# A change to a kernel

A Trainium2 kernel in raw Bass. Each change is traced through the code before it is run; then its result is given, and at the end why.

## The inputs

From the reference program:

~~~python
D_MODEL = 1024
BATCH = 1
SEQ = 512
DEPTH = 1
CTX_LEN = 256
GRID_W = 64
N_MOD = 6
ADA_SCALE = 0.5
LN_EPS = 1e-5
DN_ALPHA = (2 * DEPTH) ** 0.25
DN_BETA = (8 * DEPTH) ** -0.25
SSD_HEADS = 8
SSD_HEAD_DIM = 64
SSD_INNER = SSD_HEADS * SSD_HEAD_DIM
SSD_GROUPS = 2
SSD_STATE = 128
SSD_CONV = 3
SSD_CHUNK = 128
SSD_XBC = SSD_INNER + 2 * SSD_GROUPS * SSD_STATE
RWKV_HEADS = 4
RWKV_HEAD_DIM = 64
RWKV_WIDTH = RWKV_HEADS * RWKV_HEAD_DIM
RWKV_DECAY_LORA = 64
RWKV_ICLR_LORA = 64
RWKV_GATE_LORA = 128
RWKV_COLS = 3 * RWKV_WIDTH + 2 * RWKV_DECAY_LORA + 2 * RWKV_ICLR_LORA + RWKV_GATE_LORA
RWKV_LNX_EPS = 64e-5
GLA_HEADS = 4
GLA_KEY_DIM = 32
GLA_VAL_DIM = 64
GLA_K_WIDTH = GLA_HEADS * GLA_KEY_DIM
GLA_V_WIDTH = GLA_HEADS * GLA_VAL_DIM
GLA_GATE_LORA = 16
GLA_GATE_NORMALIZER = 16.0
GLA_CHUNK = 16
MIX_WIDTH = SSD_INNER + RWKV_WIDTH + GLA_V_WIDTH
N_EXPERTS = 64
TOP_K = 8
N_GROUPS = 8
TOPK_GROUPS = 4
EXPERT_DIM = 256
SHARED_DIM = 256
ROUTED_SCALE = 2.5
def setup_inputs(seed=0):
    out = dict(first_inputs(seed))
    for name, value in second_inputs(seed + 1).items():
        if name != "x":
            out[name + "_2"] = value
    return out
def setup_inputs(seed=0):
    import zlib
    import numpy as np
    out = dict(_drawn_inputs(seed))
    spreads = {}
    factors = {'ssd_conv_b': 3.512,
     'ssd_d': 3.195,
     'rwkv_w2': 3.695,
     'rwkv_a0': 6.4,
     'rwkv_kk': 2.67,
     'rwkv_lnx_w': 3.084,
     'rwkv_lnx_b': 4.662,
     'gla_norm_w': 2.88,
     'g_subln_2': 3.53,
     'g_ffn_2': 2.874,
     'g_final_2': 2.796}
    for name, (base, spread) in spreads.items():
        noise = np.random.default_rng([zlib.crc32(name.encode()), seed]).standard_normal(out[name].shape)
        drawn = base * np.exp(spread * noise) if base else spread * noise
        out[name] = jnp.asarray(drawn.astype(out[name].dtype))
    for name, factor in factors.items():
        out[name] = (out[name] * factor).astype(out[name].dtype)
    return out
~~~

## The kernel

This version passes the check below. Parts that the changes do not touch are left out, as marked.

~~~python
import numpy as np
import concourse.bass as bass
from concourse import mybir
from contextlib import ExitStack
F32 = mybir.dt.float32
I32 = mybir.dt.int32
ALU = mybir.AluOpType
ACT = mybir.ActivationFunctionType
AX = mybir.AxisListType
D = 1024
NIN = 3504
E05 = float(np.exp(-0.5))
ALPHA = float(2 ** 0.25)
def _const_mats():
    i = np.arange(128)
    s, t = i[:, None], i[None, :]
    m = {}
    for d in range(2):
        le = (s <= t) if d == 0 else (s >= t)
        lt = (s < t) if d == 0 else (s > t)
        gt = (s > t) if d == 0 else (s < t)
        b64 = s // 64 == t // 64
# ... lines 23 to 41 left out
    m["bd"] = s // 32 == np.arange(256)[None, :] // 64
    m["sw64"] = (s // 64 == t // 64) & ((s % 64 + 32) % 64 == t % 64)
    m["sw32"] = (s // 32 == t // 32) & ((s % 32 + 16) % 32 == t % 32)
    r0 = np.zeros((128, 128))
    r0[0] = 1
    m["row0"] = r0
    out, at, parts = {}, 0, []
# ... lines 49 to 54 left out
def _rope_tables():
    out = []
    for dim in (64, 32):
        half = dim // 2
        inv = 10000.0 ** (-np.arange(0, dim, 2, dtype=np.float32) / np.float32(dim))
        ang = np.arange(512, dtype=np.float32)[:, None] * inv.astype(np.float32)[None, :]
        c, s = np.cos(ang).T, np.sin(ang).T
        p = np.arange(128) % dim
        out.append(c[p % half])
        out.append(np.where((p < half)[:, None], -s[p % half], s[p % half]))
    return np.ascontiguousarray(np.stack(out, 1).astype(np.float32))
COLS = [("conv_w", 24), ("conv_b", 8), ("mu", 36), ("a0", 4), ("kk", 2), ("ka", 2), ("rk", 2),
        ("lnw", 2), ("lnb", 2), ("c", 8), ("cc", 8), ("g_mix", 16), ("g_ffn", 16), ("g_sub", 2),
        ("gla_w", 2), ("ssd_w", 4)]
ROWS = [("dtb", 16), ("alog", 16), ("ssd_d", 8), ("w0", 512), ("gb", 256), ("ln1w", 1024), ("ln1b", 1024),
        ("ln2w", 1024), ("ln2b", 1024), ("rb", 64), ("gfin", 1024), ("lam", 512)]
def _offsets(items):
    o, at = {}, 0
    for n, w in items:
        o[n] = (at, w)
        at += w
    return o, at
CO, CN = _offsets(COLS)
RO, RN = _offsets(ROWS)
class Queues:
    def __init__(self, nc, ctx):
        self.nc, self.ctx = nc, ctx
        self.q = {e: [] for e in ("pe", "act", "dve", "pool", "sp")}
        self.sem = {e: ctx.enter_context(nc.semaphore("s_" + e)) for e in ("pe", "act", "dve", "pool")}
        self.n = {e: 0 for e in self.sem}
        self.seen = {e: {} for e in self.q}
        self.dsem = [ctx.enter_context(nc.semaphore(f"s_dma{i}")) for i in range(48)]
        self.dn = [0] * 48
        self.dnext = 0
    def wait(self, e, *toks):
        for t in toks:
            if t is None:
                continue
            if isinstance(t, list):
                self.wait(e, *t)
                continue
            name, s, v = t
            if self.seen[e].get(name, 0) >= v:
                continue
            self.seen[e][name] = v
            self.q[e].append(lambda eng, s=s, v=v: eng.wait_ge(s, v))
    def op(self, e, fn, *toks, chain=None):
        self.wait(e, *toks)
        if (e != "pe" if chain is None else chain) and self.n[e]:
            self.wait(e, (e, self.sem[e], self.n[e]))
        self.n[e] += 1
        s = self.sem[e]
        self.q[e].append(lambda eng: fn(eng).then_inc(s, 1))
        return (e, s, self.n[e])
    def last(self, e):
        return (e, self.sem[e], self.n[e]) if self.n[e] else None
    def all(self):
        return [self.last(e) for e in self.sem]
    def dma(self, e, fn, *toks):
        i = self.dnext
        self.dnext = (i + 1) % 48
        s = self.dsem[i]
        if self.dn[i]:
            self.wait(e, (f"d{i}", s, self.dn[i]))
        self.wait(e, *toks)
        self.dn[i] += 16
        self.q[e].append(lambda eng: fn(eng).then_inc(s, 16))
        return (f"d{i}", s, self.dn[i])
    def barrier(self, engines=("pe", "act", "dve", "pool")):
        toks = self.all()
        for e in engines:
            self.wait(e, *toks)
    def emit(self):
        block = self.ctx.enter_context(self.nc.Block())
        for e, deco in (("sp", block.sync), ("act", block.scalar), ("dve", block.vector),
                        ("pool", block.gpsimd), ("pe", block.tensor)):
            lst = self.q[e]
            def body(eng, lst=lst):
                for f in lst:
                    f(eng)
            deco(body)
def run(*gens):
    gens = list(gens)
    while gens:
        for g in list(gens):
            try:
                next(g)
            except StopIteration:
                gens.remove(g)
class Ring:
    def __init__(self, K, buf, size):
        self.K, self.buf, self.size, self.pos, self.live = K, buf, size, 0, []
    def take(self, n):
        if self.pos + n > self.size:
            self.pos = 0
        a, b = self.pos, self.pos + n
        self.pos = b
        over = [x for x in self.live if x[0] < b and a < x[1]]
        self.live = [x for x in self.live if not (x[0] < b and a < x[1])]
        ent = [a, b, None]
        self.live.append(ent)
        for x in over:
            assert x[2] is not None, "ring slot still in use"
        return ent, self.buf[:, a:b], [x[2] for x in over]
    def load(self, srcs, n):
        ent, ap, over = self.take(n)
        toks = []
        for o, w, a, src in srcs:
            dst = ap[:, o:o + w]
            if a:
                dst = dst.rearrange("p (a b) -> p a b", a=a)
            toks.append(self.K.dma("sp", lambda e, dst=dst, src=src: e.dma_start(dst, src), over))
        return ent, ap, toks
def build(nc, A, out, DBG=None):
    ctx = ExitStack()
    with ctx:
        _program(nc, ctx, A, out, DBG)
def _program(nc, ctx, A, out, DBG):
    K = Queues(nc, ctx)
    op = K.op
    cmap, _ = _const_mats()
    def sb(name, shape, dt=F32, c=ctx):
        return c.enter_context(nc.sbuf_tensor(name, shape, dt))
    banks = [ctx.enter_context(nc.psum_tensor(f"ps{i}", [128, 512], F32)) for i in range(8)]
    free = [(b, None) for b in banks]
    def bank():
        b, tok = free.pop(0)
        K.wait("pe", tok)
        return b
    def give(b, *toks):
        free.append((b, list(toks)))
    def mm(o, l, r, *toks, start=True, stop=True, after=False):
        return op("pe", lambda e: e.matmul(o, l, r, start=start, stop=stop), *toks, chain=after)
    def tr(o, i, idn, *toks):
        return op("pe", lambda e: e.transpose(o, i, idn), *toks)
    def tt(o, a, b, alu, *toks, e="dve"):
        return op(e, lambda g: g.tensor_tensor(o, a, b, alu), *toks)
    def ts(o, a, s1, s2, o1, o2, *toks, e="dve"):
        if s2 is None:
            return op(e, lambda g: g.tensor_scalar(o, a, s1, None, o1), *toks)
        return op(e, lambda g: g.tensor_scalar(o, a, s1, s2, o1, o2), *toks)
    def stt(o, a, s, b, o1, o2, *toks):
        return op("dve", lambda g: g.scalar_tensor_tensor(out=o, in0=a, scalar=s, in1=b, op0=o1, op1=o2), *toks)
    def act(o, i, f, *toks, bias=None, scale=1.0, accum=None):
        kw = {"scale": scale}
        if bias is not None:
            kw["bias"] = bias
        if accum is not None:
            kw["accum_out"] = accum
        return op("act", lambda g: g.activation(o, i, f, **kw), *toks)
    def copy(o, i, *toks, e="dve"):
        if e == "act":
            return act(o, i, ACT.Copy, *toks)
        return op(e, lambda g: g.tensor_copy(o, i), *toks)
    def memset(o, v, *toks, e="pool"):
        return op(e, lambda g: g.memset(o, v), *toks)
    def recip(o, i, *toks):
        return op("dve", lambda g: g.reciprocal(o, i), *toks)
    def max8(o, i, *toks):
        return op("dve", lambda g: g.max(o, i), *toks)
    def strike(o, m, i, *toks):
        return op("dve", lambda g: g.match_replace(out=o, in_to_replace=m, in_values=i, imm_value=-3e38), *toks)
    def red(o, i, alu, *toks):
        return op("dve", lambda g: g.tensor_reduce(o, i, AX.X, alu), *toks)
    def dump(name, ap, *toks):
        if DBG is None or name not in DBG:
            return
        K.wait("sp", K.all())
        t = K.dma("sp", lambda e: e.dma_start(DBG[name], ap))
        for e in ("pe", "act", "dve", "pool"):
            K.wait(e, t)
    def bc(ap, n):
        return ap.unsqueeze(2).to_broadcast([ap.shape[0], ap.shape[1], n])
    def bcm(ap, n):
        return ap.unsqueeze(1).to_broadcast([ap.shape[0], n, ap.shape[1]])
    csb = sb("csb", [128, A["cst"].shape[1]])
    col = sb("col", [128, CN])
    xt = sb("xt", [128, 4, D])
    RS = 12288
    ringbuf = sb("ring", [128, RS])
    ring = Ring(K, ringbuf, RS)
# ... lines 236 to 238 left out
    def C(name):
        a, w = cmap[name]
        return csb[:, a:a + w]
    def cc(name, j=0, n=1):
        a = CO[name][0] + j
        return col[:, a:a + n]
    ident = C("ident")
    def rowload(dst, name, *toks, e="sp", j=0, n=None):
        a, w = RO[name]
        n = n or w
        src = A["rows"][:, a + j:a + j + n].partition_broadcast(128) if False else A["rows"][0:1, a + j:a + j + n].to_broadcast([128, n])
        return K.dma(e, lambda g: g.dma_start(dst, src), *toks)
    for e in ("pe", "dve", "act", "pool"):
        K.wait(e, t_cst, t_col)
    eps5 = sb("eps5", [128, 4])
    t_eps = memset(eps5[:, 0:1], 1e-5)
    memset(eps5[:, 1:2], 64e-5)
    memset(eps5[:, 2:3], 1e-6)
    t_eps = memset(eps5[:, 3:4], 1.0)
    K.wait("act", t_eps)
    EPS5, EPS64, EPS6, ONE = (eps5[:, j:j + 1] for j in range(4))
    stt6 = sb("stt6", [128, 2, 6])
    mv = sb("mv", [128, 2])
    rstd = sb("rstd", [128, 2])
    def ln_stats(src, *toks):
        for j in range(2):
            op("dve", lambda g, j=j: g.bn_stats(stt6[:, j, :], src[:, j * 512:(j + 1) * 512]), *toks)
        t = op("dve", lambda g: g.bn_aggr(mv[:, :], stt6[:, :, :]))
        t = act(rstd[:, 1:2], mv[:, 1:2], ACT.Sqrt, t, bias=EPS5)
        return recip(rstd[:, 0:1], rstd[:, 1:2], t)
    uT = sb("uT", [128, 8, 768])
    ym = uT[:, :, :].rearrange("p k t -> p (k t)")[:, 0:4096].rearrange("p (k t) -> p k t", k=8)
    modc = sb("modc", [128, 4, 8, 2])
    scv = sb("scv", [128, 8, 2])
    sig = sb("sigc", [128, 16])
    act(sig[:, 0:16], cc("c", 0, 16), ACT.Sigmoid)
    t = tt(sig[:, 0:16], sig[:, 0:16], cc("c", 0, 16), ALU.mult, K.last("act"))
    t_sc = copy(scv[:, :, :], sig[:, 0:16].rearrange("p (b k) -> p k b", b=2))
    def ada(sec, mrow, brow, g12=None):
        tb = K.dma("sp", lambda e: e.dma_start(brow[0:1, :], A["ada_b"][0:1, sec * D:(sec + 1) * D]), K.last("pe"))
        for h in range(2):
            w = sec * D + h * 512
            ent, wap, tk = ring.load([(0, 4096, 8, A["ada_w"][:, w:w + 512].rearrange("(k p) n -> p k n", p=128))], 4096)
            wv = wap.rearrange("p (k n) -> p k n", k=8)
            b = bank()
            mm(b[0:2, :], C("ones")[0:1, 0:2], brow[0:1, h * 512:(h + 1) * 512], tb, tk, t_sc, start=True, stop=False)
            for k in range(8):
                t = mm(b[0:2, :], scv[:, k, :], wv[:, k, :], start=False, stop=(k == 7))
            ent[2] = t
            t = act(mrow[0:2, h * 512:(h + 1) * 512], b[0:2, :], ACT.Copy, t, K.last("pe"))
            give(b, t)
            yield
        slot = {0: 0, 1: 1, 3: 2, 4: 3}.get(sec)
        if slot is not None:
            b = bank()
            for k in range(8):
                t = tr(b[:, 2 * k:2 * k + 2], mrow[0:2, k * 128:(k + 1) * 128], ident[0:2, 0:2], t)
            yield
            t = ts(modc[:, slot, :, :].rearrange("p k b -> p (k b)"), b[:, 0:16], 1.0 if slot in (1, 3) else 0.0, None, ALU.add, None, t)
            give(b, t)
        else:
            for h in range(2):
                b = bank()
                t = mm(b[:, :], C("row0")[0:2, :], mrow[0:2, h * 512:(h + 1) * 512], t)
                t2 = act(g12[:, 0 if sec == 2 else 1, h * 512:(h + 1) * 512], b[:, :], ACT.Copy, t)
                give(b, t2)
        yield
    with ExitStack() as s0:
# ... lines 307 to 324 left out
    xn = sb("xn", [128, 2, D], c=uctx)
    t_ctx = K.dma("sp", lambda e: e.dma_start(ctxt[:, :, :], A["ctx"].rearrange("(b p) d -> p b d", p=128)), K.all())
    t_mod = K.last("dve")
    xnt = [None, None]
    for b6 in range(6):
        src = ctxt[:, b6, :] if b6 < 2 else xt[:, b6 - 2, :]
        ln_stats(src, t_x, t_ctx)
        ts(xn[:, b6 % 2, :], src, mv[:, 0:1], rstd[:, 0:1], ALU.subtract, ALU.mult, xnt[b6 % 2])
        tn = K.last("dve")
        s = 1 if b6 < 2 else 0
        for hf in range(2):
# ... lines 336 to 354 left out
    def wload(c0, n):
        ent, wap, tk = ring.load([(0, 8 * n, 8, A["w_in"][:, c0:c0 + n].rearrange("(k p) n -> p k n", p=128))], 8 * n)
        return ent, wap.rearrange("p (k n) -> p k n", k=8), tk
    def proj_tok(wv, lo, n, b6, tk):
        b = bank()
        for k in range(8):
            t = mm(b[:, 0:n], uT[:, k, b6 * 128:(b6 + 1) * 128], wv[:, k, lo:lo + n], t_u, tk, start=(k == 0), stop=(k == 7))
        return b, t
    def proj_ch(wv, lo, n, tk, ctxtoo=True):
        b = bank()
        for k in range(8):
            t = mm(b[0:n, :], wv[:, k, lo:lo + n], uT[:, k, 256:768], t_u, tk, start=(k == 0), stop=(k == 7))
        b2 = None
        if ctxtoo:
            b2 = bank()
            for k in range(8):
                t = mm(b2[0:n, 0:256], wv[:, k, lo:lo + n], uT[:, k, 0:256], start=(k == 0), stop=(k == 7))
        return b, b2, t
    ent, wv, tk = wload(1536, 16)
# ... lines 374 to 377 left out
    ent[2] = K.last("pe")
# ... lines 379 to 381 left out
    act(sp1, sp1, ACT.Exp, scale=-1.0)
    t = act(sp1, sp1, ACT.Ln, bias=ONE)
    t_dt = stt(dtf, dtf, 0.0, sp1, ALU.max, ALU.add, t)
    ent, wv, tk = wload(0, 512)
# ... lines 386 to 389 left out
    ent[2] = K.last("pe")
    ent, wv, tk = wload(3248, 256)
# ... lines 392 to 395 left out
    ent[2] = K.last("pe")
    ent, wv, tk = wload(2832, 384)
# ... lines 398 to 401 left out
    b, b2, t = proj_ch(wv, 0, 128, tk)
    t1 = copy(gkT[:, 256:768], b[:, :], t, e="act")
    t2 = copy(gkT[:, 0:256], b2[:, 0:256], t, e="act")
    give(b, t1)
    give(b2, t2)
    ent[2] = K.last("pe")
    ent, wv, tk = wload(2704, 128)
    b, _, t = proj_ch(wv, 0, 128, tk, False)
    t1 = act(gqT[:, :], b[:, :], ACT.Copy, t, scale=32 ** -0.5)
    give(b, t1)
    ent[2] = t
    ent, wv, tk = wload(3216, 32)
    b, b2, t = proj_ch(wv, 0, 32, tk)
    t1 = copy(gdT[:, 256:768], b[0:32, :], t, e="act")
    t2 = copy(gdT[:, 0:256], b2[0:32, 0:256], t, e="act")
    give(b, t1)
    give(b2, t2)
    ent[2] = t
# ... lines 420 to 428 left out
        ent, wv, tk = wload(c0, w)
# ... lines 430 to 461 left out
        ent[2] = K.last("pe")
# ... lines 463 to 467 left out
    FW = [0, 1, 2, 3, 4, 5]
    BW = [1, 0, 5, 4, 3, 2]
    ORD = (FW, BW)
# ... lines 471 to 476 left out
    big, scr, over = ring.take(8704)
# ... lines 478 to 502 left out
        t1 = act(xst[:, u, :], b[:, :], ACT.Copy, t, K.last("dve"))
# ... lines 504 to 507 left out
        t2 = act(btk[:, u, :], b[:, 0:256], ACT.Copy, t)
# ... lines 509 to 572 left out
    seen = set()
# ... lines 574 to 604 left out
    big, scr, over = ring.take(8704)
# ... lines 606 to 618 left out
    t1 = K.dma("sp", lambda e: e.dma_start(gux[:, :], A["gux"]), K.all())
    t2 = K.dma("sp", lambda e: e.dma_start(gbr[:, :], A["rows"][0:1, RO["gb"][0]:RO["gb"][0] + 256]), K.all())
# ... lines 621 to 631 left out
    act(gf, gf, ACT.Exp, scale=-1.0)
# ... lines 633 to 635 left out
    def gla_unit(d, b6, first, s_in):
# ... lines 637 to 643 left out
        t3 = ts(cq[:, :], b[:, 0:128], 640.0, -640.0, ALU.min, ALU.max, t, K.last("act"))
        pe0 = K.last("pe")
        t2 = act(eq[:, 3, :], b[:, 384:512], ACT.Exp, t, pe0, K.last("dve"), scale=1.0 / 16)
# ... lines 647 to 657 left out
        S = Sg[:, d, :, :]
# ... lines 659 to 701 left out
    seen = set()
# ... lines 703 to 753 left out
        for lo, n_ in ((0, 512), (512, 256)):
# ... lines 755 to 761 left out
        for lo, n_ in ((0, 512), (512, 256)):
# ... lines 763 to 780 left out
    big, scr, over = ring.take(8192)
# ... lines 782 to 785 left out
    OPC = scr[:, 4096:5120].rearrange("p (a q t) -> p a q t", a=4, q=2)
    OPT = scr[:, 5120:6144].rearrange("p (a c) -> p a c", a=4)
    BV = sb("BV", [128, 256], c=s4)
    U0 = sb("U0", [128, 256], c=s4)
    TK = sb("TK", [128, 2, 128], c=s4)
    SA = sb("SA", [128, 256], c=s4)
    Hr = sb("Hr", [128, 2, 2, 64], c=s4)
    memset(Hr[:, :, :, :], 0.0, e="dve")
    def v4(x):
        return x.rearrange("p (h t) -> p h t", h=4)
    def hp(h):
        return slice(64 * (h % 2), 64 * (h % 2) + 64), h // 2
    def rw_unit(d, b6, first):
# ... lines 799 to 832 left out
        t_t = t
        def prod(i, j, msk, dst):
            b = bank()
            for h in (0, 2, 1, 3):
                ps_, q = hp(h)
                t = mm(b[:, h * 128:(h + 1) * 128], OPC[ps_, i, q, :], OPC[ps_, j, q, :], t_c, after=h == 1)
            t = tt(dst[:, :, :], v4(b[:, :]), bcm(C(msk), 4), ALU.mult, t)
            give(b, t)
            return t
# ... lines 842 to 915 left out
    seen = set()
# ... lines 917 to 925 left out
    t5 = tmp[:, 0:512]
    t6 = tmp2[:, 0:512]
    X = slice(256, 768)
# ... lines 929 to 956 left out
    K.barrier()
    s3.close()
    m1.close()
    g12 = sb("g12", [128, 2, D])
    with ExitStack() as s0:
        mrow = sb("mrow2", [2, D], c=s0)
        brow = sb("brow2", [1, D], c=s0)
        for s in (2, 3, 4, 5):
            run(ada(s, mrow, brow, g12))
        K.barrier()
    m2 = ExitStack()
    hT = sb("hT", [128, 8, 512], c=m2)
    fac = sb("fac", [128, 4, D], c=m2)
    wtok = sb("wtok", [128, 4, 64], c=m2)
    m3 = ExitStack()
    lnr = sb("lnr", [128, 4, D], c=m3)
    xn = sb("xn2", [128, 2, D], c=m3)
    rwt = sb("rwt", [128, 8, 64], c=m3)
    rb = sb("rb", [128, 64], c=m3)
    sel = sb("sel", [128, 64], c=m3)
    sco = sb("sco", [128, 64], c=m3)
    m8 = sb("m8", [128, 8, 8], c=m3)
    gs = sb("gs", [128, 32], c=m3)
    K.wait("sp", K.all())
    tl = [rowload(lnr[:, 0, :], "ln1w"), rowload(lnr[:, 1, :], "ln1b"),
          K.dma("sp", lambda e: e.dma_start(rwt[:, :, :], A["router_w"].rearrange("(k p) n -> p k n", p=128))),
          rowload(rb[:, :], "rb")]
    def out_proj(W, i, src, dst_fn):
        pass
    ents = []
    for hf in range(2):
        ent, wap, tk = ring.load([(0, 4096, 8, A["w_out"][:, hf * 512:(hf + 1) * 512].rearrange("(k p) n -> p k n", p=128))], 4096)
        wv = wap.rearrange("p (k n) -> p k n", k=8)
# ... lines 990 to 998 left out
        ent[2] = K.last("pe")
    def layer_norm(x, w, bb, *toks):
        ln_stats(x, *toks)
        ts(x, x, mv[:, 0:1], rstd[:, 0:1], ALU.subtract, ALU.mult)
        tt(x, x, w, ALU.mult, *toks)
        return tt(x, x, bb, ALU.add)
    xnt = [None, None]
    for i in range(4):
        layer_norm(xt[:, i, :], lnr[:, 0, :], lnr[:, 1, :], *tl)
        ln_stats(xt[:, i, :])
        tn = ts(xn[:, i % 2, :], xt[:, i, :], mv[:, 0:1], rstd[:, 0:1], ALU.subtract, ALU.mult, xnt[i % 2])
        for hf in range(2):
            b = bank()
            for k in range(4):
                t = tr(b[:, k * 128:(k + 1) * 128], xn[:, i % 2, (hf * 4 + k) * 128:(hf * 4 + k + 1) * 128], ident, tn)
            xnt[i % 2] = t
            for k in range(4):
                kk = hf * 4 + k
                t2 = act(hT[:, kk, i * 128:(i + 1) * 128], b[:, k * 128:(k + 1) * 128], ACT.Identity, t,
                         bias=modc[:, 2, kk, 0:1], scale=modc[:, 3, kk, 0:1])
            give(b, t2)
    t_h = K.last("act")
    dump("x1", xt[:, :, :])
    dump("hT", hT[:, :, :])
    for i in range(4):
# ... lines 1024 to 1037 left out
        tt(s3_, s3_, bc(gs[:, 24:32], 8), ALU.add)
        max8(gs[:, 8:16], sel[:, :])
        strike(sel[:, :], gs[:, 8:16], sel[:, :])
        ts(sel[:, :], sel[:, :], -2e38, None, ALU.is_lt, None)
        tt(sel[:, :], sel[:, :], sco[:, :], ALU.mult)
        red(gs[:, 0:1], sel[:, :], ALU.add)
        recip(gs[:, 1:2], gs[:, 0:1])
        ts(wtok[:, i, :], sel[:, :], gs[:, 1:2], 2.5, ALU.mult, ALU.mult)
    dump("wtok", wtok[:, :, :])
    K.barrier()
    m3.close()
    m4 = ExitStack()
    hid = sb("hid", [128, 2, 2, 512], c=m4)
    gsl = sb("gsl", [128, 2, 512], c=m4)
    hrel = [None, None]
    gi = 0
    for e in range(65):
        src = A["ew"][e] if e < 64 else A["sw"]
        ent, wap, tk = ring.load([(0, 6144, 0, src)], 6144)
        w1 = wap[:, 0:2048].rearrange("p (k n) -> p k n", k=8)
        w3 = wap[:, 2048:4096].rearrange("p (k n) -> p k n", k=8)
        w2 = wap[:, 4096:6144].rearrange("p (k n) -> p k n", k=2)
        H = hid[:, e % 2, :, :]
        for f in range(2):
            b = bank()
            for k in range(8):
                t = mm(b[:, :], w1[:, k, f * 128:(f + 1) * 128], hT[:, k, :], tk, t_h, start=(k == 0), stop=(k == 7))
            b2 = bank()
            for k in range(8):
                t2 = mm(b2[:, :], w3[:, k, f * 128:(f + 1) * 128], hT[:, k, :], start=(k == 0), stop=(k == 7))
            g = gsl[:, gi % 2, :]
            t = act(g, b[:, :], ACT.Silu, t, hrel[gi % 2])
            give(b, t)
            t = tt(H[:, f, :], g, b2[:, :], ALU.mult, t, t2)
            hrel[gi % 2] = t
            give(b2, t)
            gi += 1
        t_h2 = t
        for i in range(4):
            for n_ in range(2):
                b = bank()
                for f in range(2):
                    t = mm(b[:, :], H[:, f, i * 128:(i + 1) * 128], w2[:, f, n_ * 512:(n_ + 1) * 512], t_h2, start=(f == 0), stop=(f == 1))
                o = fac[:, i, n_ * 512:(n_ + 1) * 512]
                if e == 0:
                    t = ts(o, b[:, :], wtok[:, i, 0:1], None, ALU.mult, None, t)
                elif e < 64:
                    t = stt(o, b[:, :], wtok[:, i, e:e + 1], o, ALU.mult, ALU.add, t)
                else:
                    t = tt(o, b[:, :], o, ALU.add, t)
                give(b, t)
        ent[2] = K.last("pe")
    dump("fac", fac[:, :, :])
    K.barrier()
    m4.close()
# ... lines 1093 to 1102 left out
    m2.close()
    m6 = ExitStack()
    hT = sb("hT2", [128, 8, 512], c=m6)
    xn = sb("xn3", [128, D], c=m6)
    rope = sb("rope", [128, 4, 512], c=m6)
    t_rope = K.dma("sp", lambda e: e.dma_start(rope[:, :, :], A["rope"]), K.all())
    lamr = sb("lamr", [128, 512], c=m6)
    lms = sb("lms", [128, 8], c=m6)
# ... lines 1111 to 1122 left out
        tt(lms[:, 6 + l:7 + l], lms[:, 5:6], lms[:, 4:5], ALU.subtract, K.last("act"))
        ts(lms[:, 6 + l:7 + l], lms[:, 6 + l:7 + l], -li, None, ALU.add, None)
    def rms_rows(x, *toks):
        act(xn[:, :], x, ACT.Square, K.last("dve"), K.last("pe"), *toks, accum=mv[:, 0:1])
        act(rstd[:, 1:2], mv[:, 0:1], ACT.Sqrt, bias=EPS6, scale=1.0 / D)
        return recip(rstd[:, 0:1], rstd[:, 1:2], K.last("act"))
    def rms_T(gname, l):
        for i in range(4):
            rms_rows(xt[:, i, :])
            tn = ts(xn[:, :], xt[:, i, :], rstd[:, 0:1], None, ALU.mult, None, K.last("pe"))
            for hf in range(2):
                b = bank()
                for k in range(4):
                    t = tr(b[:, k * 128:(k + 1) * 128], xn[:, (hf * 4 + k) * 128:(hf * 4 + k + 1) * 128], ident, tn)
                for k in range(4):
                    kk = hf * 4 + k
                    t2 = act(hT[:, kk, i * 128:(i + 1) * 128], b[:, k * 128:(k + 1) * 128], ACT.Copy, t,
                             scale=cc(gname, l * 8 + kk))
                give(b, t2)
        return K.last("act")
    for l in range(2):
        t_h = rms_T("g_mix", l)
# ... lines 1145 to 1151 left out
        W2 = A["w_in_2"][l]
        def wl2(c0, n_):
            ent, wap, tk = ring.load([(0, 8 * n_, 8, W2[:, c0:c0 + n_].rearrange("(k p) n -> p k n", p=128))], 8 * n_)
            return ent, wap.rearrange("p (k n) -> p k n", k=8), tk
        rr = [None, None]
        n_ = 0
# ... lines 1158 to 1187 left out
        ent, wv, tk = wl2(3456, 8)
# ... lines 1189 to 1194 left out
        ent[2] = K.last("pe")
# ... lines 1196 to 1198 left out
        big, scr, over = ring.take(2048)
        for e in ("dve", "act", "pool"):
            K.wait(e, over)
        P = scr[:, 0:1024].rearrange("p (a b) -> p a b", a=2)
        PT = scr[:, 1024:2048].rearrange("p (a b c) -> p a b c", a=2, b=4)
        m8b = sb(f"m8b{l}", [128, 8], c=at)
        st = sb(f"st{l}", [128, 16], c=at)
        K.barrier()
        pn = 0
        def softmax(b, ns, bias, slot, k, *toks):
            p_ = P[:, slot, 0:ns]
            t = stt(p_, b[:, 0:ns], 0.125, bias, ALU.mult, ALU.add, *toks)
            give(b, t)
            red(st[:, k:k + 1], p_, ALU.max)
            t = ts(st[:, k:k + 1], st[:, k:k + 1], -1.0, None, ALU.mult, None)
            t = act(p_, p_, ACT.Exp, t, bias=st[:, k:k + 1], accum=st[:, k + 1:k + 2])
            return recip(st[:, k + 2:k + 3], st[:, k + 1:k + 2], t)
        for i in range(4):
            qs = slice(i * 128, (i + 1) * 128)
            ns = 128 * (i + 1)
            S_, W_, B_ = sc[:, 0:ns], wk[:, 0:ns], bi[:, 0:ns]
# ... lines 1220 to 1296 left out
        for hf in range(2):
# ... lines 1298 to 1313 left out
        gsl = sb(f"gsl{l}", [128, 2, 512], c=ff)
        t_h = rms_T("g_ffn", l)
# ... lines 1316 to 1336 left out
        for hf in range(2):
# ... lines 1338 to 1356 left out
    for i in range(4):
        rms_rows(xt[:, i, :])
        t = stt(xt[:, i, :], xt[:, i, :], rstd[:, 0:1], gfr, ALU.mult, ALU.mult, t_gf)
        t_o = K.dma("sp", lambda e, i=i: e.dma_start(od[:, i, :], xt[:, i, :]), t)
        K.wait("sp", t_o)
    for i in range(48):
        if K.dn[i]:
            K.wait("sp", (f"d{i}", K.dsem[i], K.dn[i]))
    m6.close()
    K.emit()
def _layout(I):
    a = {k: np.asarray(v) for k, v in I.items()}
    def colp(v):
        return v.reshape(-1, 128).T
# ... lines 1371 to 1383 left out
    def bdiag(x, n):
        k, m = x.shape[1:]
        o = np.zeros((n, 2 * m), x.dtype)
        for i in range(2):
            o[i * k:(i + 1) * k, i * m:(i + 1) * m] = x[i]
        return o
    def expert(w1, w3, w2):
        n = w1.shape[0]
        f = lambda w, k: w.reshape(n, k, 128, -1).transpose(0, 2, 1, 3).reshape(n, 128, -1)
        return np.concatenate([f(w1, 8), f(w3, 8), f(w2, 2)], 2)
    W = a["w_in_2"]
    ik = W[:, :, 1792:1824]
    w_in_2 = np.concatenate([W[:, :, 0:1024], W[:, :, 1832:2856], W[:, :, 1536:1792], ik, ik, ik, ik,
# ... lines 1397 to 1409 left out
def _declare(nc, arrays):
    return {k: nc.dram_tensor("in_" + k, v.shape, mybir.dt.from_np(v.dtype), kind="ExternalInput").ap()
            for k, v in arrays.items()}
def kernel(**inputs):
    import concourse.bacc as _bacc
    from concourse.bass_utils import run_bass_kernel_spmd as _run
    nc = _bacc.Bacc("TRN2", target_bir_lowering=False, num_devices=1)
    arrays = _layout(inputs)
    A = _declare(nc, arrays)
    out = nc.dram_tensor("out", (512, 1024), F32, kind="ExternalOutput").ap()
    build(nc, A, out)
    r = _run(nc, [{"in_" + k: v for k, v in arrays.items()}], core_ids=[0])
    return r.results[0]["out"].reshape(1, 512, 1024)
~~~

## The check

Each version is built for the chip and then run in the instruction-level simulator with its race detector on. The run must end, and the outputs must be finite and agree with the reference within bounds. A version can fail by a data race, a semaphore race, a deadlock, NaN or inf, wrong values, a read of memory that it has not written, or a refusal by the build. The simulator fills memory that was never written with NaN and refuses most reads of bytes that still belong to an earlier tile.

## Change 1, to the kernel above

~~~diff
--- before.py
+++ after.py
@@ -42,6 +42,11 @@
     m["bd"] = s // 32 == np.arange(256)[None, :] // 64
     m["sw64"] = (s // 64 == t // 64) & ((s % 64 + 32) % 64 == t % 64)
     m["sw32"] = (s // 32 == t // 32) & ((s % 32 + 16) % 32 == t % 32)
+    m["iota"] = t + 0 * s
+    m["one8"] = np.ones((128, 64))
+    ii = np.arange(128)[:, None]
+    m["ii"] = ii
+    m["tri64"] = (s < t)[:, 0:64]
     r0 = np.zeros((128, 128))
     r0[0] = 1
     m["row0"] = r0
@@ -83,9 +88,10 @@
         self.sem = {e: ctx.enter_context(nc.semaphore("s_" + e)) for e in ("pe", "act", "dve", "pool")}
         self.n = {e: 0 for e in self.sem}
         self.seen = {e: {} for e in self.q}
-        self.dsem = [ctx.enter_context(nc.semaphore(f"s_dma{i}")) for i in range(48)]
-        self.dn = [0] * 48
-        self.dnext = 0
+        self.dsem = [ctx.enter_context(nc.semaphore(f"s_dma{i}")) for i in range(56)]
+        self.dn = [0] * 56
+        self.dnext = [0, 0]
+        self.parts, self.tag = {}, ""
     def wait(self, e, *toks):
         for t in toks:
             if t is None:
@@ -101,29 +107,52 @@
     def op(self, e, fn, *toks, chain=None):
         self.wait(e, *toks)
         if (e != "pe" if chain is None else chain) and self.n[e]:
-            self.wait(e, (e, self.sem[e], self.n[e]))
+            self.wait(e, (self.tag + e, self.sem[e], self.n[e]))
         self.n[e] += 1
         s = self.sem[e]
         self.q[e].append(lambda eng: fn(eng).then_inc(s, 1))
-        return (e, s, self.n[e])
+        return (self.tag + e, s, self.n[e])
     def last(self, e):
-        return (e, self.sem[e], self.n[e]) if self.n[e] else None
+        return (self.tag + e, self.sem[e], self.n[e]) if self.n[e] else None
     def all(self):
         return [self.last(e) for e in self.sem]
     def dma(self, e, fn, *toks):
-        i = self.dnext
-        self.dnext = (i + 1) % 48
+        sw, hw = e == "pool", len(self.dsem) - len(self.dsem) // 7
+        i = self.dnext[sw]
+        self.dnext[sw] = (i + 1) % (len(self.dsem) - hw if sw else hw)
+        i += hw * sw
         s = self.dsem[i]
         if self.dn[i]:
-            self.wait(e, (f"d{i}", s, self.dn[i]))
+            self.wait(e, (f"{self.tag}d{i}", s, self.dn[i]))
         self.wait(e, *toks)
         self.dn[i] += 16
         self.q[e].append(lambda eng: fn(eng).then_inc(s, 16))
-        return (f"d{i}", s, self.dn[i])
+        return (f"{self.tag}d{i}", s, self.dn[i])
     def barrier(self, engines=("pe", "act", "dve", "pool")):
         toks = self.all()
         for e in engines:
             self.wait(e, *toks)
+    def part(self, name):
+        self.saved = (self.q, self.sem, self.n, self.seen, self.dsem, self.dn, self.dnext)
+        new = lambda n: self.ctx.enter_context(self.nc.semaphore(n))
+        if name not in self.parts:
+            self.parts[name] = ({e: new(f"{name}_{e}") for e in self.sem}, {e: 0 for e in self.sem},
+                                [new(f"{name}_d{i}") for i in range(14)], [0] * 14)
+        self.sem, self.n, self.dsem, self.dn = self.parts[name]
+        self.tag = name
+        self.q = {e: [] for e in self.q}
+        self.seen = {e: {} for e in self.q}
+        self.dnext = [0, 0]
+    def part_end(self, guard):
+        sub = self.q
+        self.q, self.sem, self.n, self.seen, self.dsem, self.dn, self.dnext = self.saved
+        self.tag = ""
+        for e in self.q:
+            def body(eng, e=e):
+                with guard(e, eng):
+                    for f in sub[e]:
+                        f(eng)
+            self.q[e].append(body)
     def emit(self):
         block = self.ctx.enter_context(self.nc.Block())
         for e, deco in (("sp", block.sync), ("act", block.scalar), ("dve", block.vector),
@@ -268,7 +297,7 @@
         return recip(rstd[:, 0:1], rstd[:, 1:2], t)
     uT = sb("uT", [128, 8, 768])
     ym = uT[:, :, :].rearrange("p k t -> p (k t)")[:, 0:4096].rearrange("p (k t) -> p k t", k=8)
-    modc = sb("modc", [128, 4, 8, 2])
+    modc = sb("modc", [128, 2, 8, 2])
     scv = sb("scv", [128, 8, 2])
     sig = sb("sigc", [128, 16])
     act(sig[:, 0:16], cc("c", 0, 16), ACT.Sigmoid)
@@ -288,7 +317,7 @@
             t = act(mrow[0:2, h * 512:(h + 1) * 512], b[0:2, :], ACT.Copy, t, K.last("pe"))
             give(b, t)
             yield
-        slot = {0: 0, 1: 1, 3: 2, 4: 3}.get(sec)
+        slot = {0: 0, 1: 1}.get(sec)
         if slot is not None:
             b = bank()
             for k in range(8):
@@ -300,7 +329,8 @@
             for h in range(2):
                 b = bank()
                 t = mm(b[:, :], C("row0")[0:2, :], mrow[0:2, h * 512:(h + 1) * 512], t)
-                t2 = act(g12[:, 0 if sec == 2 else 1, h * 512:(h + 1) * 512], b[:, :], ACT.Copy, t)
+                t2 = act(g12[:, {2: 0, 5: 1, 3: 2, 4: 3}[sec], h * 512:(h + 1) * 512], b[:, :], ACT.Identity, t,
+                         bias=1.0 if sec == 4 else 0.0)
                 give(b, t2)
         yield
     with ExitStack() as s0:
@@ -957,7 +987,7 @@
     K.barrier()
     s3.close()
     m1.close()
-    g12 = sb("g12", [128, 2, D])
+    g12 = sb("g12", [128, 4, D])
     with ExitStack() as s0:
         mrow = sb("mrow2", [2, D], c=s0)
         brow = sb("brow2", [1, D], c=s0)
@@ -965,7 +995,14 @@
             run(ada(s, mrow, brow, g12))
         K.barrier()
     m2 = ExitStack()
+    hD = nc.dram_tensor("h_rows", (512, D), F32, kind="Internal").ap()
+    yD = nc.dram_tensor("y_rows", (4096, D), F32, kind="Internal").ap()
+    t_hds = []
     hT = sb("hT", [128, 8, 512], c=m2)
+    w8 = sb("w8", [128, 4, 8], c=m2)
+    msk = sb("msk", [128, 4, 64], c=m2)
+    idx = sb("idx", [128, 96, 2], I32, c=m2)
+    ovi = sb("ovi", [1, 33], I32, c=m2)
     fac = sb("fac", [128, 4, D], c=m2)
     wtok = sb("wtok", [128, 4, 64], c=m2)
     m3 = ExitStack()
@@ -1006,16 +1043,17 @@
     for i in range(4):
         layer_norm(xt[:, i, :], lnr[:, 0, :], lnr[:, 1, :], *tl)
         ln_stats(xt[:, i, :])
-        tn = ts(xn[:, i % 2, :], xt[:, i, :], mv[:, 0:1], rstd[:, 0:1], ALU.subtract, ALU.mult, xnt[i % 2])
+        ts(xn[:, i % 2, :], xt[:, i, :], mv[:, 0:1], rstd[:, 0:1], ALU.subtract, ALU.mult, xnt[i % 2])
+        tt(xn[:, i % 2, :], xn[:, i % 2, :], g12[:, 3, :], ALU.mult)
+        tn = tt(xn[:, i % 2, :], xn[:, i % 2, :], g12[:, 2, :], ALU.add)
+        t_hd = K.dma("sp", lambda e, i=i, xn=xn: e.dma_start(hD[i * 128:(i + 1) * 128, :], xn[:, i % 2, :]), tn)
+        t_hds.append(t_hd)
         for hf in range(2):
             b = bank()
             for k in range(4):
                 t = tr(b[:, k * 128:(k + 1) * 128], xn[:, i % 2, (hf * 4 + k) * 128:(hf * 4 + k + 1) * 128], ident, tn)
-            xnt[i % 2] = t
-            for k in range(4):
-                kk = hf * 4 + k
-                t2 = act(hT[:, kk, i * 128:(i + 1) * 128], b[:, k * 128:(k + 1) * 128], ACT.Identity, t,
-                         bias=modc[:, 2, kk, 0:1], scale=modc[:, 3, kk, 0:1])
+            xnt[i % 2] = [t, t_hd]
+            t2 = act(hT[:, hf * 4:hf * 4 + 4, i * 128:(i + 1) * 128], v4(b[:, :]), ACT.Copy, t)
             give(b, t2)
     t_h = K.last("act")
     dump("x1", xt[:, :, :])
@@ -1038,55 +1076,260 @@
         tt(s3_, s3_, bc(gs[:, 24:32], 8), ALU.add)
         max8(gs[:, 8:16], sel[:, :])
         strike(sel[:, :], gs[:, 8:16], sel[:, :])
-        ts(sel[:, :], sel[:, :], -2e38, None, ALU.is_lt, None)
-        tt(sel[:, :], sel[:, :], sco[:, :], ALU.mult)
+        ts(msk[:, i, :], sel[:, :], -2e38, None, ALU.is_lt, None)
+        tt(sel[:, :], msk[:, i, :], sco[:, :], ALU.mult)
         red(gs[:, 0:1], sel[:, :], ALU.add)
         recip(gs[:, 1:2], gs[:, 0:1])
         ts(wtok[:, i, :], sel[:, :], gs[:, 1:2], 2.5, ALU.mult, ALU.mult)
     dump("wtok", wtok[:, :, :])
     K.barrier()
     m3.close()
+    BIG = 1048576.0
     m4 = ExitStack()
-    hid = sb("hid", [128, 2, 2, 512], c=m4)
+    BF = mybir.dt.bfloat16
+    rk = sb("rk", [128, 4, 96], c=m4)
+    jr = sb("jr", [128, 4, 64], c=m4)
+    val = sb("val", [128, 4, 96, 4], BF, c=m4)
+    eT = sb("eT", [64, 2, 512], c=m4)
+    ot = sb("ot", [64, 3, 32], c=m4)
+    nb = sb("nb", [64, 8], c=m4)
+    Pm = sb("Pm", [128, 3, 4, 128], BF, c=m4)
+    ixf = sb("ixf", [128, 96, 2], c=m4)
+    j8 = sb("j8", [128, 8, 64], c=m4)
+    iota = C("iota")
+    b = bank()
+    for i in range(4):
+        for i2 in range(i):
+            mm(b[:, 64 * i:64 * i + 64], C("ones"), msk[:, i2, :], K.last("dve"), start=(i2 == 0), stop=False)
+        t = mm(b[:, 64 * i:64 * i + 64], C("g128_1"), msk[:, i, :], K.last("dve"), start=(i == 0), stop=True)
+    mf = msk[:, :, :]
+    ts(rk[:, :, 0:64], mf, -BIG, BIG, ALU.mult, ALU.add)
+    t = tt(rk[:, :, 0:64], rk[:, :, 0:64], b[:, 0:256].rearrange("p (i e) -> p i e", i=4), ALU.add, t)
+    give(b, t)
+    for i in range(4):
+        op("dve", lambda g, i=i: g.tensor_tensor_scan(jr[:, i, :], C("one8"), msk[:, i, :], 0.0, ALU.mult, ALU.add))
+    tt(jr[:, :, :], jr[:, :, :], mf, ALU.subtract)
+    for i in range(4):
+        tt(j8[:, :, :], bcm(jr[:, i, :], 8), bc(iota[:, 0:8], 64), ALU.is_equal)
+        tt(j8[:, :, :], j8[:, :, :], bcm(wtok[:, i, :], 8), ALU.mult)
+        red(w8[:, i, :], j8[:, :, :], ALU.add)
+    b = bank()
+    for i in range(4):
+        t = mm(b[0:64, 0:1], msk[:, i, :], C("ones")[:, 0:1], start=(i == 0), stop=(i == 3))
+    ts(nb[:, 0:1], b[0:64, 0:1], 128.5, None, ALU.is_gt, None, t)
+    ts(nb[:, 1:2], b[0:64, 0:1], 256.5, None, ALU.is_gt, None)
+    t = ts(nb[:, 2:3], b[0:64, 0:1], 384.5, None, ALU.is_gt, None)
+    give(b, t)
+    tt(nb[:, 3:4], nb[:, 0:1], nb[:, 1:2], ALU.add)
+    t = tt(nb[:, 3:4], nb[:, 3:4], nb[:, 2:3], ALU.add)
+    b = bank()
+    t = mm(b[0:64, 0:1], C("tri64")[0:64, :], nb[:, 3:4], t)
+    t = copy(nb[:, 4:5], b[0:64, 0:1], t)
+    give(b, t)
+    tt(nb[:, 5:6], nb[:, 4:5], nb[:, 3:4], ALU.add)
+    O = ot[:, 0, :]
+    i32_ = iota[0:64, 0:32]
+    ts(O, i32_, nb[:, 4:5], None, ALU.is_ge, None)
+    ts(ot[:, 1, :], i32_, nb[:, 5:6], None, ALU.is_lt, None)
+    tt(O, O, ot[:, 1, :], ALU.mult)
+    ts(ot[:, 1, :], i32_, nb[:, 4:5], 1.0, ALU.subtract, ALU.add)
+    stt(ot[:, 1, :], ot[:, 1, :], -128.0, O, ALU.mult, ALU.mult)
+    t_O = K.last("dve")
+    b = bank()
+    mm(b[0:1, 0:32], C("ii")[0:64, :], O, t_O)
+    t = mm(b[0:1, 32:33], nb[:, 3:4], C("ones")[0:64, 0:1])
+    t_ov = copy(ovi[0:1, :], b[0:1, 0:33], t)
+    give(b, t_ov)
+    for q, src in enumerate((rk[:, :, 0:64], jr[:, :, :])):
+        b = bank()
+        for i in range(4):
+            t = tr(b[0:64, i * 128:(i + 1) * 128], src[:, i, :], ident, t_O)
+        t = copy(eT[:, q, :], b[0:64, :], t, e="act")
+        give(b, t)
+    b = bank()
+    for i in range(4):
+        mm(b[:, 32 * i:32 * i + 32], eT[:, 0, i * 128:(i + 1) * 128], O, t, start=True, stop=False)
+        t1 = mm(b[:, 32 * i:32 * i + 32], C("ones")[0:64, :], ot[:, 1, :], start=False, stop=True)
+    for i in range(4):
+        t2 = mm(b[:, 128 + 32 * i:160 + 32 * i], eT[:, 1, i * 128:(i + 1) * 128], O)
+    copy(rk[:, :, 64:96], b[:, 0:128].rearrange("p (i e) -> p i e", i=4), t2)
+    copy(val[:, :, 64:96, 2], b[:, 128:256].rearrange("p (i e) -> p i e", i=4))
+    copy(val[:, :, 0:64, 2], jr[:, :, :])
+    t = K.last("dve")
+    give(b, t)
+    memset(val[:, :, :, 3], 1.0, e="dve")
+    for i in range(4):
+        memset(val[:, i, :, 0], float(i), e="dve")
+        ts(val[:, i, :, 1], iota[:, 0:96], 0.0, C("ii"), ALU.mult, ALU.add)
+    t_val = K.last("dve")
+    bi_ = bank()
+    pmr = [None] * 3
+    pmt = [None] * 96
+    for n_ in range(96):
+        t = tt(Pm[:, n_ % 3, :, :], bcm(iota, 4), bc(rk[:, :, n_], 128), ALU.is_equal, pmr[n_ % 3])
+        for i in range(4):
+            t = mm(bi_[:, 4 * n_:4 * n_ + 4], Pm[:, n_ % 3, i, :], val[:, i, n_, :], t, t_val, start=(i == 0), stop=(i == 3))
+        pmr[n_ % 3] = t
+    R4 = bi_[:, 0:384].rearrange("p (b c) -> p b c", c=4)
+    off = sb("off", [128, 96], c=m4)
+    cvi = sb("cvi", [128, 96, 4], c=m4)
+    t = copy(cvi[:, :, :], R4, t)
+    give(bi_, t)
+    ts(off[:, :], cvi[:, :, 3], -BIG, BIG, ALU.mult, ALU.add)
+    stt(ixf[:, :, 0], cvi[:, :, 0], 128.0, cvi[:, :, 1], ALU.mult, ALU.add)
+    stt(ixf[:, :, 1], ixf[:, :, 0], 8.0, cvi[:, :, 2], ALU.mult, ALU.add)
+    tt(ixf[:, :, :], ixf[:, :, :], bc(off[:, :], 2), ALU.add)
+    t_ix = copy(idx[:, :, :], ixf[:, :, :])
+    dump("idx", ixf[:, :, :])
+    K.barrier()
+    m4.close()
+    m4 = ExitStack()
+    hid = sb("hid", [128, 2, 512], c=m4)
     gsl = sb("gsl", [128, 2, 512], c=m4)
-    hrel = [None, None]
-    gi = 0
-    for e in range(65):
-        src = A["ew"][e] if e < 64 else A["sw"]
-        ent, wap, tk = ring.load([(0, 6144, 0, src)], 6144)
-        w1 = wap[:, 0:2048].rearrange("p (k n) -> p k n", k=8)
-        w3 = wap[:, 2048:4096].rearrange("p (k n) -> p k n", k=8)
-        w2 = wap[:, 4096:6144].rearrange("p (k n) -> p k n", k=2)
-        H = hid[:, e % 2, :, :]
-        for f in range(2):
-            b = bank()
-            for k in range(8):
-                t = mm(b[:, :], w1[:, k, f * 128:(f + 1) * 128], hT[:, k, :], tk, t_h, start=(k == 0), stop=(k == 7))
-            b2 = bank()
-            for k in range(8):
-                t2 = mm(b2[:, :], w3[:, k, f * 128:(f + 1) * 128], hT[:, k, :], start=(k == 0), stop=(k == 7))
-            g = gsl[:, gi % 2, :]
-            t = act(g, b[:, :], ACT.Silu, t, hrel[gi % 2])
+    hg = sb("hg", [128, 3, D], c=m4)
+    hgT = sb("hgT", [128, 2, 8, 128], c=m4)
+    hd2 = sb("hd2", [128, 2, 256], c=m4)
+    hdT = sb("hdT", [128, 2, 2, 128], c=m4)
+    sl = sb("sl", [128, 2, 256], c=m4)
+    yb = sb("yb", [128, 3, D], c=m4)
+    t_hg = memset(hg[:, :, :], 0.0)
+    K.wait("pool", t_hds, t_ix, t_hg)
+    def block(n_, load_w, st):
+        g3, g2 = n_ % 3, n_ % 2
+        t_g = K.dma("pool", lambda e: e.indirect_dma_start(
+            out=hg[:, g3, :], out_offset=None, in_=hD, in_offset=bass.IndirectOffsetOnAxis(ap=idx[:, n_, 0:1], axis=0),
+            bounds_check=511, oob_is_err=False), st["hg"][g3])
+        yield
+        for q in range(2):
+            b = bank()
+            for k in range(4):
+                t = tr(b[:, k * 128:(k + 1) * 128], hg[:, g3, (q * 4 + k) * 128:(q * 4 + k + 1) * 128], ident, t_g, t_hg)
+            t2 = copy(hgT[:, g2, 4 * q:4 * q + 4, :], v4(b[:, :]), t, st["hgT"][g2], e="act" if q else "dve")
+            if q == 0:
+                ta = t2
+            give(b, t2)
+        st["hg"][g3] = t
+        yield
+        e1, wa, tk1 = load_w(0, 4096)
+        wv = wa.rearrange("p (k n) -> p k n", k=8)
+        b = bank()
+        for k in range(8):
+            t = mm(b[:, :], hgT[:, g2, k, :], wv[:, k, :], ta, t2, tk1, start=(k == 0), stop=(k == 7))
+        e1[2] = t
+        st["hgT"][g2] = t
+        t3 = act(sl[:, g2, :], b[:, 0:256], ACT.Silu, t, st["sl"][g2])
+        t4 = tt(hd2[:, g2, :], sl[:, g2, :], b[:, 256:512], ALU.mult, t3, st["hd2"][g2])
+        st["sl"][g2] = t4
+        give(b, t4)
+        yield
+        b = bank()
+        for q in range(2):
+            t = tr(b[:, q * 128:(q + 1) * 128], hd2[:, g2, q * 128:(q + 1) * 128], ident, t4)
+        st["hd2"][g2] = t
+        t = act(hdT[:, g2, :, :], b[:, 0:256].rearrange("p (q s) -> p q s", q=2), ACT.Copy, t, st["hdT"][g2])
+        give(b, t)
+        yield
+        e2, wb, tk2 = load_w(4096, 2048)
+        w2 = wb.rearrange("p (k n) -> p k n", k=2)
+        te = []
+        for q in range(2):
+            b = bank()
+            for k in range(2):
+                t5 = mm(b[:, :], hdT[:, g2, k, :], w2[:, k, q * 512:(q + 1) * 512], t, tk2, start=(k == 0), stop=(k == 1))
+            t6 = copy(yb[:, g3, q * 512:(q + 1) * 512], b[:, :], t5, st["yb"][g3], e="act" if q else "dve")
+            te.append(t6)
+            give(b, t6)
+        e2[2] = t5
+        st["hdT"][g2] = t5
+        t_s = K.dma("pool", lambda e: e.indirect_dma_start(
+            out=yD, out_offset=bass.IndirectOffsetOnAxis(ap=idx[:, n_, 1:2], axis=0), in_=yb[:, g3, :], in_offset=None,
+            bounds_check=4095, oob_is_err=False), *te)
+        st["yb"][g3] = t_s
+        st["all"].append(t_s)
+        yield
+    def fresh():
+        return {"hg": [None] * 3, "hgT": [None] * 2, "sl": [None] * 2, "hd2": [None] * 2, "hdT": [None] * 2,
+                "yb": [None] * 3, "all": []}
+    def static_w(e):
+        return lambda lo, n: ring.load([(0, n, 0, A["ew"][e][:, lo:lo + n])], n)
+    st = fresh()
+    live = []
+    for n_ in range(64 + 4):
+        for g in list(live):
+            if next(g, None) is None and g.gi_frame is None:
+                live.remove(g)
+        if n_ < 64:
+            g = block(n_, static_w(n_), st)
+            next(g)
+            live.append(g)
+    for g in live:
+        for _ in g:
+            pass
+    ent, wap, tk = ring.load([(0, 6144, 0, A["sw"])], 6144)
+    wv = wap[:, 0:4096].rearrange("p (k n) -> p k n", k=8)
+    w2 = wap[:, 4096:6144].rearrange("p (k n) -> p k n", k=2)
+    for f in range(2):
+        b = bank()
+        for k in range(8):
+            t = mm(b[:, :], wv[:, k, f * 128:(f + 1) * 128], hT[:, k, :], tk, t_h, start=(k == 0), stop=(k == 7))
+        b2 = bank()
+        for k in range(8):
+            t2 = mm(b2[:, :], wv[:, k, 256 + f * 128:384 + f * 128], hT[:, k, :], start=(k == 0), stop=(k == 7))
+        t = act(gsl[:, f, :], b[:, :], ACT.Silu, t)
+        give(b, t)
+        t = tt(hid[:, f, :], gsl[:, f, :], b2[:, :], ALU.mult, t, t2)
+        give(b2, t)
+    t_h2 = t
+    for i in range(4):
+        for n_ in range(2):
+            b = bank()
+            for f in range(2):
+                t = mm(b[:, :], hid[:, f, i * 128:(i + 1) * 128], w2[:, f, n_ * 512:(n_ + 1) * 512], t_h2, start=(f == 0), stop=(f == 1))
+            t = copy(fac[:, i, n_ * 512:(n_ + 1) * 512], b[:, :], t, e="act")
             give(b, t)
-            t = tt(H[:, f, :], g, b2[:, :], ALU.mult, t, t2)
-            hrel[gi % 2] = t
-            give(b2, t)
-            gi += 1
-        t_h2 = t
-        for i in range(4):
-            for n_ in range(2):
-                b = bank()
-                for f in range(2):
-                    t = mm(b[:, :], H[:, f, i * 128:(i + 1) * 128], w2[:, f, n_ * 512:(n_ + 1) * 512], t_h2, start=(f == 0), stop=(f == 1))
-                o = fac[:, i, n_ * 512:(n_ + 1) * 512]
-                if e == 0:
-                    t = ts(o, b[:, :], wtok[:, i, 0:1], None, ALU.mult, None, t)
-                elif e < 64:
-                    t = stt(o, b[:, :], wtok[:, i, e:e + 1], o, ALU.mult, ALU.add, t)
-                else:
-                    t = tt(o, b[:, :], o, ALU.add, t)
-                give(b, t)
-        ent[2] = K.last("pe")
+    ent[2] = K.last("pe")
+    K.barrier(("pe", "act", "dve", "pool", "sp"))
+    for e in K.q:
+        K.wait(e, t_ov, st["all"])
+    nreg = {}
+    def load_n(e):
+        def f(eng):
+            nreg[e] = eng.alloc_register("over_" + e)
+            eng.reg_load(nreg[e], ovi[0:1, 32:33])
+        K.q[e].append(f)
+    for e in K.q:
+        load_n(e)
+    ent, scr, over = ring.take(6144)
+    K.wait("sp", over)
+    mfree = free[:]
+    for i in range(32):
+        K.part("ov")
+        free[:] = [(b, None) for b in banks]
+        def dyn_w(lo, n, i=i, scr=scr):
+            def f(eng):
+                v = eng.value_load(ovi[0:1, i:i + 1], min_val=0, max_val=63)
+                return eng.dma_start(scr[:, lo:lo + n], A["ew"][bass.ds(v, 1), :, lo:lo + n].rearrange("o p n -> p (o n)"))
+            return [0, 0, None], scr[:, lo:lo + n], [K.dma("sp", f)]
+        so = fresh()
+        for _ in block(64 + i, dyn_w, so):
+            pass
+        for e in K.q:
+            K.wait(e, K.all(), so["all"])
+        K.part_end(lambda e, eng, i=i: eng.If_cmp(nreg[e], i, "IS_GT"))
+    free[:] = mfree
+    ent[2] = K.all()
+    K.barrier()
+    m4.close()
+    m4 = ExitStack()
+    yr = sb("yr", [128, 2, 4, D], c=m4)
+    yv = yD.rearrange("(i p j) d -> i p j d", p=128, j=8)
+    yt = [None, None]
+    for i in range(4):
+        for q in range(2):
+            t = K.dma("sp", lambda e, i=i, q=q: e.dma_start(yr[:, q, :, :], yv[i, :, 4 * q:4 * q + 4, :]), yt[q])
+            for j in range(4):
+                t2 = stt(fac[:, i, :], yr[:, q, j, :], w8[:, i, 4 * q + j:4 * q + j + 1], fac[:, i, :], ALU.mult, ALU.add, t)
+            yt[q] = t2
     dump("fac", fac[:, :, :])
     K.barrier()
     m4.close()
@@ -1103,8 +1346,8 @@
     m2.close()
     m6 = ExitStack()
     hT = sb("hT2", [128, 8, 512], c=m6)
-    xn = sb("xn3", [128, D], c=m6)
-    rope = sb("rope", [128, 4, 512], c=m6)
+    xn = g12[:, 1, :]
+    rope = g12[:, 2:4, :].rearrange("p a (b n) -> p (a b) n", b=2)
     t_rope = K.dma("sp", lambda e: e.dma_start(rope[:, :, :], A["rope"]), K.all())
     lamr = sb("lamr", [128, 512], c=m6)
     lms = sb("lms", [128, 8], c=m6)
@@ -1123,13 +1366,13 @@
         tt(lms[:, 6 + l:7 + l], lms[:, 5:6], lms[:, 4:5], ALU.subtract, K.last("act"))
         ts(lms[:, 6 + l:7 + l], lms[:, 6 + l:7 + l], -li, None, ALU.add, None)
     def rms_rows(x, *toks):
-        act(xn[:, :], x, ACT.Square, K.last("dve"), K.last("pe"), *toks, accum=mv[:, 0:1])
+        act(xn, x, ACT.Square, K.last("dve"), K.last("pe"), *toks, accum=mv[:, 0:1])
         act(rstd[:, 1:2], mv[:, 0:1], ACT.Sqrt, bias=EPS6, scale=1.0 / D)
         return recip(rstd[:, 0:1], rstd[:, 1:2], K.last("act"))
     def rms_T(gname, l):
         for i in range(4):
             rms_rows(xt[:, i, :])
-            tn = ts(xn[:, :], xt[:, i, :], rstd[:, 0:1], None, ALU.mult, None, K.last("pe"))
+            tn = ts(xn, xt[:, i, :], rstd[:, 0:1], None, ALU.mult, None, K.last("pe"))
             for hf in range(2):
                 b = bank()
                 for k in range(4):
@@ -1359,7 +1602,7 @@
         t = stt(xt[:, i, :], xt[:, i, :], rstd[:, 0:1], gfr, ALU.mult, ALU.mult, t_gf)
         t_o = K.dma("sp", lambda e, i=i: e.dma_start(od[:, i, :], xt[:, i, :]), t)
         K.wait("sp", t_o)
-    for i in range(48):
+    for i in range(len(K.dn)):
         if K.dn[i]:
             K.wait("sp", (f"d{i}", K.dsem[i], K.dn[i]))
     m6.close()
@@ -1390,7 +1633,8 @@
     def expert(w1, w3, w2):
         n = w1.shape[0]
         f = lambda w, k: w.reshape(n, k, 128, -1).transpose(0, 2, 1, 3).reshape(n, 128, -1)
-        return np.concatenate([f(w1, 8), f(w3, 8), f(w2, 2)], 2)
+        w13 = np.concatenate([w1.reshape(n, 8, 128, -1), w3.reshape(n, 8, 128, -1)], 3)
+        return np.concatenate([w13.transpose(0, 2, 1, 3).reshape(n, 128, -1), f(w2, 2)], 2)
     W = a["w_in_2"]
     ik = W[:, :, 1792:1824]
     w_in_2 = np.concatenate([W[:, :, 0:1024], W[:, :, 1832:2856], W[:, :, 1536:1792], ik, ik, ik, ik,
~~~

### Trace

1. Inventory, in diff order.
 - Constants `iota`, `one8`, `ii`, `tri64` add 257 columns to `csb`.
 - `Queues` has 56 DMA semaphores, split into 48 hardware and 8 pool. `part`/`part_end` add 4+14 more and a guard.
 - `modc` shrinks to 2 slots. `g12` grows to 4 rows, filled by `ada`.
 - DRAM `h_rows` and `y_rows` appear, with `w8`, `msk`, `idx`, `ovi` in m2.
 - The m3 loop modulates `xn` by rows and stores it to `hD`.
 - The first m4 builds ranks and indices. The second m4 runs gather, expert and scatter for 64 blocks, the shared expert, then 32 guarded blocks. A third m4 combines through `yr`.
 - `xn` and `rope` alias `g12`, and the `expert` layout is interleaved.

2. Semaphore split. 56//7 = 8, so `hw` = 48. Pool DMAs use d48..d55, sp uses d0..d47. The 9th pool DMA reuses d48 and first emits `self.wait(e, (f"{self.tag}d{i}", s, self.dn[i]))` at 16. Every wait value has one possible set of increments. The total is 4+56+18 = 78, under the 256 on the core, of which some are reserved.

3. Modulation. `{2: 0, 5: 1, 3: 2, 4: 3}[sec]` puts shift in row 2 and 1+scale in row 3 through the bias. `row0` selects batch row 0, as `modc[..., 0:1]` did. `xn*g12[3]+g12[2]` matches the removed activation. The ACT copy into `hT` takes [128,4,128] from one bank; shapes agree.

4. Ranks. `g128_1` is defined in left-out lines. If it is strict s<t, the first bank gives exclusive ranks 0..511. For mask 1, `-BIG+BIG` is 0. The scan minus mask gives slots 0..7 for selected experts. Groups in each bank run one after another, so a later `start=True` clears bits of groups already finished. The extra block count per expert is ceil(c/128)-1, and over 4096 assignments it sums to at most 31, inside 32 columns.

5. Indices. bf16 holds i (0..3), p (0..127), slot (0..8) and 1 exactly. Block 0: `Pm` matches rank 0..127. Block 95 ends at column 384 of 512. A filled row gives token and token*8+slot. An empty row gives about 2^20, beyond 511 and 4095, so it is dropped. An unused overflow column has all ranks 0 and gives finite nonsense, but its block is guarded off.

6. Main pipeline. Block 0 gathers at iteration 0, transposes at 1, multiplies at 2, forms `hdT` at 3 and `yb` at 4. Block 2 writes `hgT` slot 0 at iteration 3, and block 0 recorded `st["hgT"][0]` at 2. Block 3 gathers into `hg` slot 0 at 3; the token was set at 1. Block 3 writes `yb` slot 0 at 7; block 0 recorded its scatter at 4. Block 63 drains in the last iterations and the tail loop. Ring entries get their token in the stage that takes them, so the assert holds. Scatter rows are distinct per (token, slot), so unordered scatters touch different rows.

7. Guarded blocks. Is a skipped block's count ever awaited? `IS_GT` i is monotone, so once skipped, all later parts are skipped, and outer tokens use other semaphores. Each executed part ends with every engine, sp included, waiting on `K.all()` and `so["all"]`. That orders reuse of `scr`, `hg` and `yb` in later parts against part 0.

8. Combine. `yv` row (i*128+p)*8+j equals the scatter index. sp waited on `st["all"]` before `yr`. With `expert`, columns 0:256 are w1 and 256:512 w3, as the block reads them.

9. New DMA reads of a scoped buffer. `t_hd = K.dma("sp", ... hD[...], xn[:, i % 2, :])` reads `xn2`, a tile of m3. Who waits for it? i=0 and i=1 are awaited by DVE at i=2 and i=3 through `xnt[i % 2] = [t, t_hd]`. For i=2 and i=3 no later trip consumes the list. The first printed wait is `K.wait("pool", t_hds, t_ix, t_hg)`, far below.

10. Does `K.barrier()` before `m3.close()` cover it? `all()` is `[self.last(e) for e in self.sem]`, and `sem` holds only pe, act, dve, pool. DMA semaphores are absent. The Trainium skill's DMA page says the ordering available is the completion semaphore at its full increment; issue gives none. So the i=2 and i=3 reads may still be in flight when m3 is freed.

11. Do later tiles land on those bytes before that wait? Offsets from the end of m2: `lnr` takes 0..16384, `xn2` slot 0 is 16384..20480 (trip 2), slot 1 is 20480..28672 at its start half, 20480..24576 (trip 3). First m4: rk 1536, jr 1024, val 3072, eT 4096, ot 384, nb 32, Pm 3072, ixf 768, j8 2048 sum to 16032. `off` is 16032..16416 and `cvi` 16416..17952. Both enter slot 0, and DVE writes them by `copy(cvi[:, :, :], R4, t)` and `ts(off...)`.

12. Correction to step 11's slot 1 range: it is 20480..24576 only. Second m4: hid 4096 and gsl 4096 put `hg` at 8192..20480, covering slot 0 whole. `t_hg = memset(hg[:, :, :], 0.0)` on pool is queued before the pool wait on `t_hds`, and the tokens it carries are only pool's own. `hgT` on slot 1 comes after a gather behind that wait, so it is ordered.

13. Can something else order it indirectly? A semaphore reuse on sp comes 48 DMAs later, and no engine between here and `cvi` waits on a DMA token in printed code; `dump` returns with DBG None. Router lines 1024 to 1037 are partly left out; `t_hd` is a new name and the diff shows no use there. The read of `xn2` slot 0 stays unordered with the DVE and pool writes.

14. Weighing. Left unproved are the `If_cmp` and register forms, float bias 1.0, and the space total, which cannot be formed. The met fault is the trip-2 `hD` store reading `xn[:, 0, :]` while `off`, `cvi` and then the `hg` memset write the same bytes with no wait on its semaphore. In time the store would probably finish first, but the race detector should report the missing order. The forecast is a data race.

Verdict before the run: it fails with a data race (chance of passing: 21 in 100).

### Result

The version failed with a data race.

~~~text
RaceCondition: Single-core race (core 0)
WRITE(cvi) without proper synchronization with prior op READ(xn2) that updates s_dma2 to 32, but this WRITE only waited on s_dma2 >= 16. The prior op is SDMA packets on HWDGE queue of SP (qSPDynamicHW) engines 0,1,2,3,4,5,6,7,8,9,10,11,12,13,14,15 (#50 on engine 0).
Prior Instruction I-143 :  SP DMACopy wait:S[s_dve]>=1046 out=[dt.float32@h_rows_set+262144:[[1024, 128], [1, 1024]]] in=[dt.float32@xn2_set:[[2048, 128], [1, 1024]]] queue=qSPDynamicHW mode=Copy oob_is_err=True cce_op=AluOpType.bypass single_packet=False ant_dge_precooked=True  update:S[s_dma2]+=16
Current Instruction I-10176 : DVE TensorCopy wait:S[s_dve]>=1288 out=[dt.float32@cvi_set:[[384, 128], [1, 384]]] in=[dt.float32@ps5_set:[[512, 128], [1, 384]]]  update:S[s_dve]++1
~~~

## Trying a fix

Steps 9 to 12 found this. The read's DRAM offset 262144 is row 256, so trip 2, and it raises `s_dma2` to 32; the `cvi` write had only waited for 16. Every engine must wait on `t_hds` before `m3.close()`, which also covers trip 3 and the `hg` memset.

~~~diff
--- before.py
+++ after.py
@@ -1084,4 +1084,6 @@
     dump("wtok", wtok[:, :, :])
     K.barrier()
+    for e in K.q:
+        K.wait(e, t_hds)
     m3.close()
     BIG = 1048576.0
~~~

Each engine now waits for all four `hD` stores before anything is written over `xn2`, so `off`, `cvi` and `hg` are ordered. No tile or semaphore is added, and the four tokens are already issued, so no deadlock should arise. An increment of `s_dma2` beyond 32 comes after the wait of `sp` for 32. The risk is a hidden fault in the indirect transfers, the guarded blocks or the values, since the run stopped before them. Chance of passing: 68 in 100.

The patched version passed the check.

The run confirms the cure in the simulator; the patched version was not run on a chip. "Every engine must wait" and the place before `m3.close()` overstate the need: by the code, a wait of DVE on the trip-2 store before `copy(cvi[:, :, :], R4, t)` suffices. That copy stands before the write of `off`, and pool's memset of `hg` follows the later `K.barrier()`, in which pool waits for DVE. Trip 3 was already ordered by the gather behind pool's wait. The patch also makes `sp` hold its next ring loads until the stores have completed, which this fault does not need.

## Why change 1 failed

The completion semaphore, at its full increment, orders a DMA's data. The rule is from the Trainium skill's DMA page, and the message and the code bear it out. Before the change only DVE and PE instructions used `xn2`, so the engine semaphores in `K.barrier()` covered it. On a chip nothing orders the pair either, though the store was issued far earlier and would probably finish first.

The trace in hindsight. The forecast before the first run was right; steps 9 to 11 decided it. Step 12's "covering slot 0 whole" is a second unordered pair, pool's memset against the same store; it was not reported, since the checker stopped at the first pair, and the patch covers pool too. Step 7's reasoning on skipped blocks and the doubts on `If_cmp`, registers and bias 1.0 are settled in the simulator by the patched version, which keeps those lines. Step 4 rested on the left-out `g128_1`. Step 6 passed over the test `g.gi_frame is None`: `next` always gives None there, so the frame test alone decides; the patched version keeps it and passes.

False: step 13, "no engine between here and `cvi` waits on a DMA token in printed code". After the i=2 store, DVE still waits at i=3 for the i=1 store through `xnt`. That token is of the i=1 store, which was issued before the i=2 store and proves nothing of it, so the conclusion stands.

To carry over. To carry over: when a change adds a DMA that reads a scoped tile, check that its completion is awaited ahead of every later engine write to those bytes; a barrier built from engine semaphores, as here, leaves it out.
